# A change to a kernel

A Trainium2 kernel in raw Bass. Each change is traced through the code before it is run; then its result is given, and at the end why.

## The inputs

From the reference program:

~~~python
D_MODEL = 1024
BATCH = 1
SEQ = 1024
DEPTH = 1
SSM_WIDTH = D_MODEL // 2
SSM_GROUP = 16
SSM_GROUPS = SSM_WIDTH // SSM_GROUP
SSM_STATE = 64
N_HEADS = 8
HEAD_DIM = 64
ATTN_WIDTH = N_HEADS * HEAD_DIM
KV_DIM = HEAD_DIM
IDX_HEADS = 4
IDX_DIM = 64
INDEX_TOPK = 256
Q_BLOCK = 128
N_BRANCH = 2
D_FF = -(-8 * D_MODEL // (3 * 256)) * 256
RMS_EPS = 1e-6
DT_MIN = 1e-3
DT_MAX = 1e-1
IN_SIZES = (SSM_WIDTH, ATTN_WIDTH, KV_DIM, KV_DIM, IDX_HEADS * IDX_DIM, IDX_DIM, IDX_HEADS, N_BRANCH * D_MODEL)
IN_COLS = sum(IN_SIZES)
IN_SPLITS = tuple(int(s) for s in np.cumsum(IN_SIZES)[:-1])
DEPTH_2 = 2
SSD_HEAD_DIM = 64
SSD_WIDTH = D_MODEL
SSD_HEADS = SSD_WIDTH // SSD_HEAD_DIM
SSD_GROUPS = 4
SSD_STATE = 128
SSD_CONV = 4
SSD_CHUNK = 128
SSD_CONV_CH = SSD_WIDTH + 2 * SSD_GROUPS * SSD_STATE
DA_QK_DIM = 64
DA_V_DIM = 128
DA_HEADS = D_MODEL // DA_V_DIM
DA_QK_WIDTH = DA_HEADS * 2 * DA_QK_DIM
DA_WIDTH = DA_HEADS * DA_V_DIM
REL_BUCKETS = 32
REL_MAX_DIST = 128
def setup_inputs(seed=0):
    out = dict(first_inputs(seed))
    for name, value in second_inputs(seed + 1).items():
        if name != "x":
            out[name + "_2"] = value
    return out
def setup_inputs(seed=0):
    import zlib
    import numpy as np
    out = dict(_drawn_inputs(seed))
    spreads = {}
    factors = {'norm1_g': 3.127,
     'A_re': 8.0,
     'B_re': 3.105,
     'B_im': 3.172,
     'C_re': 3.15,
     'C_im': 3.205,
     'b_glu': 8.0,
     'q_norm_g': 8.0,
     'k_norm_g': 8.0,
     'idx_k_norm_g': 6.019}
    for name, (base, spread) in spreads.items():
        noise = np.random.default_rng([zlib.crc32(name.encode()), seed]).standard_normal(out[name].shape)
        drawn = base * np.exp(spread * noise) if base else spread * noise
        out[name] = __import__('jax').numpy.asarray(drawn.astype(out[name].dtype))
    for name, factor in factors.items():
        out[name] = (out[name] * factor).astype(out[name].dtype)
    return out
~~~

## The kernel

This version passes the check below. Parts that the changes do not touch are left out, as marked.

~~~python
from contextlib import ExitStack
import numpy as np
import concourse.bass as bass
from concourse import mybir
from concourse.alu_op_type import AluOpType as ALU
F32 = mybir.dt.float32
F32R = mybir.dt.float32r
U32 = mybir.dt.uint32
ACT = mybir.ActivationFunctionType
AX = mybir.AxisListType
P = 128
L = 1024
D = 1024
TT = L // P
KD = D // P
NC = 512
EPS = 1e-6
DMA = 16
HUGE = 1e30
class Place:
# ... lines 21 to 43 left out
        for first, end in runs:
            eng.sem_clear(range(first, end))
        self.cleared, Place.left = self.cleared + Place.left, []
    def sb(self, name, shape, dt=F32, side="left"):
        return self.ctx.enter_context(self.nc.sbuf_tensor(f"{self.tag}_{name}", shape, dt, side=side))
    def ps(self, name, shape, dt=F32):
        return self.ctx.enter_context(self.nc.psum_tensor(f"{self.tag}_{name}", shape, dt))
# ... lines 51 to 56 left out
class Link:
# ... lines 58 to 70 left out
    def end(self, turns):
# ... lines 72 to 111 left out
        at = 0
# ... lines 113 to 173 left out
        self.sa, self.sw = begun.sa + self.more_sa, begun.sw + self.more_sw
# ... lines 175 to 212 left out
def input_norm(nc, tag, x, g, XT, ident, pre, ss):
    with Place(nc, tag) as pl:
# ... lines 215 to 233 left out
        with nc.Block(no_gpsimd_drain=True) as block:
# ... lines 235 to 244 left out
            def _(act):
# ... lines 246 to 248 left out
                def upper(p, k):
                    act.wait_ge(turned, p * KD + k + 1)
                    act.activation(XT[:, 0, k, p * NC:(p + 1) * NC], pT[:, k, :], ACT.Copy,
                                   scale=gc[:, k:k + 1]).then_inc(hi, 1)
# ... lines 253 to 312 left out
S_J = S_GROUPS // 2
# ... lines 314 to 316 left out
S_E, S_CP = 2 * S_J * S_C, 2 * S_J * (S_T + 1) * S_CH
# ... lines 318 to 332 left out
        self.at = {n: self.small[:, i, :] for i, n in enumerate(names)}
# ... lines 334 to 356 left out
def first_projection(nc, tag, XT, segments, pre, ss, kept):
# ... lines 358 to 364 left out
    at, PW, cB, CP, Wn, E = ss.at, ss.PW, ss.cB, ss.CP, ss.Wn, ss.E
# ... lines 366 to 368 left out
    with Place(nc, tag) as pl:
# ... lines 370 to 378 left out
        moved = pl.sem("group_moved")
# ... lines 380 to 559 left out
def reduce_tokens(nc, tag, AT, W, res, out, g, begun, turns=None, XT=None, pre=None, after=()):
# ... lines 561 to 563 left out
    NS = 3
    final = XT is None
    F0 = begun.n
    with Place(nc, tag) as pl:
        a, w = begun.a, begun.w
        sa, sw = begun.sa + begun.spare_sa, begun.sw + begun.spare_sw
        sa = sa + [pl.sb(f"sa{i}", [P, 2, NC], F32R) for i in range(len(sa), NS)]
        sw = sw + [pl.sb(f"sw{i}", [P, 2, D], F32R) for i in range(len(sw), NS)]
# ... lines 572 to 608 left out
        with nc.Block(no_gpsimd_drain=True) as block:
# ... lines 610 to 661 left out
            def _(act):
# ... lines 663 to 670 left out
                def upper(p, k):
                    act.wait_ge(turned, p * KD + k + 1)
                    act.activation(XT[:, 0, k, p * NC:(p + 1) * NC], pT[:, k, :], ACT.Copy,
                                   scale=gc[:, k:k + 1]).then_inc(hi, 1)
# ... lines 675 to 704 left out
            def _(dve):
# ... lines 706 to 722 left out
                def scale(t):
# ... lines 724 to 799 left out
def reduce_tokens_seven(nc, tag, AT, W, res, out, g, begun, turns, X7, W_next):
# ... lines 801 to 803 left out
    NS = 3
    F0 = begun.n
    with Place(nc, tag) as pl:
        a, w = begun.a, begun.w
        sa, sw = X7.sa, X7.sw
# ... lines 809 to 852 left out
        with nc.Block(no_gpsimd_drain=True) as block:
# ... lines 854 to 902 left out
            def _(act):
# ... lines 904 to 911 left out
                def move_early(k):
                    act.wait_ge(turned, k + 1)
                    act.activation(feature(0, k), tokens(pT[:, k, :]), ACT.Copy, scale=gc[:, k:k + 1])
                    act.activation(X7.moving(("B11", "B21")[k // KH], 0, k % KH), pT[:, k, :], ACT.Copy,
                                   scale=gc[:, k:k + 1]).then_inc(early, 1)
# ... lines 917 to 1042 left out
    at = {key: i for i, key in enumerate(order)}
# ... lines 1044 to 1258 left out
def merge_branches(nc, tag, ysT, yaT, Ws, Wa, gT, mT, begun):
    KS = 4
    G = 2 * KD
    with Place(nc, tag) as pl:
# ... lines 1263 to 1273 left out
        first = pl.sem("first_branch_summed")
# ... lines 1275 to 1352 left out
A_H, A_D = 8, 64
I_H = 4
# ... lines 1355 to 1360 left out
def sparse_prepare(nc, tag, p1, gains, F, V, wi, ident, ss, kept):
# ... lines 1362 to 1364 left out
    with Place(nc, tag) as pl:
# ... lines 1366 to 1386 left out
        moved = pl.sem("scan_group_moved")
        out_st = [pl.sem(f"scan_stored{b}") for b in range(B)]
        with nc.Block(no_gpsimd_drain=True) as block:
# ... lines 1390 to 1420 left out
            def _(pool):
# ... lines 1422 to 1426 left out
                for t in range(TT):
# ... lines 1428 to 1431 left out
                    for q0, n, c in ((0, A_H, 0), (A_H, 1, K0 - Q0), (A_H + 1, 1, KI0 - Q0)):
                        v = row[:, s, c:c + n * A_D].rearrange("p (h d) -> p h d", d=A_D)
                        last = pool.tensor_tensor(sq[:, s, q0:q0 + n, :], v, v, ALU.mult)
                    last.then_inc(squared, 1)
            @block.scalar
            def _(act):
# ... lines 1438 to 1446 left out
                for t in range(TT):
# ... lines 1448 to 1454 left out
                    act.activation(wi[:, t:t + 1, :], row[:, s, WI0 - Q0:R].unsqueeze(1), ACT.Copy,
                                   scale=I_H ** -0.5 * A_D ** -0.5).then_inc(copied, 1)
# ... lines 1457 to 1464 left out
            def _(dve):
                link = Link(dve, chain)
                for t in range(TT):
# ... lines 1468 to 1477 left out
                    for q0, n, c, o in ((0, A_H, 0, 0), (A_H, 1, K0 - Q0, 4), (A_H, 1, K0 - Q0, 4.5),
                                        (A_H + 1, 1, KI0 - Q0, 7), (A_H + 1, 1, KI0 - Q0, 7.5)):
                        dst = xs[:, s, :, :].rearrange("p a b -> p (a b)")[:, int(o * P):int(o * P) + n * A_D]
                        last = dve.tensor_tensor(dst.rearrange("p (h d) -> p h d", d=A_D),
# ... lines 1482 to 1490 left out
            def _(pe):
# ... lines 1492 to 1505 left out
                for t in range(TT):
# ... lines 1507 to 1509 left out
                    for k in range(8):
                        last = pe.transpose(pT[:, t % 2, k, :], xs[:, t % 2, k, :], ident[:, :])
                    last.then_inc(turned, 1)
# ... lines 1513 to 1523 left out
def masks_and_gates(nc, tag, F, wi, M, XT, Wg, gT, constants):
# ... lines 1525 to 1528 left out
    NB = len(blocks)
    ON_ACT = (NB - 2, NB - 1)
# ... lines 1531 to 1538 left out
    with Place(nc, tag) as pl:
# ... lines 1540 to 1571 left out
        moved = pl.sem("group_moved")
# ... lines 1573 to 1581 left out
        with nc.Block(no_gpsimd_drain=True) as block:
            @block.sync
            def _(sp):
# ... lines 1585 to 1589 left out
                for c in range(chunks):
                    for g in range(G):
# ... lines 1592 to 1595 left out
                        sp.wait_ge(moved, i + 1)
# ... lines 1597 to 1601 left out
            def _(pe):
# ... lines 1603 to 1613 left out
                for c in range(chunks):
                    s = c % 2
                    pe.wait_ge(split, c + 1)
                    for g in range(G):
                        i, m, h = c * G + g, g // 2, g % 2
                        if i >= B:
                            pe.wait_ge(moved, i - B + 1)
# ... lines 1621 to 1623 left out
            def _(act):
                def evict(i):
# ... lines 1626 to 1628 left out
                    act.activation(stage[:, i % B, :], g_acc[:, i % B, :], ACT.Sigmoid).then_inc(moved, 1)
# ... lines 1630 to 1645 left out
                def mask(j):
                    b, _, upto = tail(j)
                    act.wait_ge(chosen, j + 1)
                    act.activation(M[:, mask_at(blocks[b]):mask_at(blocks[b]) + width[b]], upto, ACT.Copy,
                                   scale=HUGE, bias=-HUGE).then_inc(masked, 1)
# ... lines 1651 to 1663 left out
            def _(dve):
# ... lines 1665 to 1704 left out
                last = slice(ON_ACT[0], NB)
# ... lines 1706 to 1715 left out
                dve.sem_inc(ranked, 1)
# ... lines 1717 to 1761 left out
def attend_and_scan(nc, tag, F, V, M, ident, yT, p1, prm, kept, ysT):
# ... lines 1763 to 1775 left out
    with Place(nc, tag) as pl:
        X = pl.sb("X", [P, 2, 2, L], F32R)
        K = pl.sb("K", [P, 2, L], F32R)
        S = pl.sb("S", [P, 3, L])
        E = pl.sb("E", [P, 2, L])
# ... lines 1781 to 1786 left out
        pE = pl.ps("pE", [P, TT, P])
        pO = pl.ps("pO", [P, 2, P])
# ... lines 1789 to 1803 left out
        CP = s_wide[:, :].rearrange("p (j a n) -> p a j n", a=2, n=P)
# ... lines 1805 to 1814 left out
        moved = pl.sem("exp_moved")
# ... lines 1816 to 1839 left out
        gate = pl.sem("mix_gates_ready")
        gated = pl.sem("mix_gated")
        s_st = pl.sem("scan_output_stored")
        with nc.Block(no_gpsimd_drain=True) as block:
            @block.sync
            def _(sp):
                sp.dma_start(uc, p1[:, 0:S_W].rearrange("(c s) f -> c s f", s=S_T)).then_inc(uc_ld, DMA)
                sp.dma_start(WT, kept["WT"].rearrange("p (a j n) -> p a j n", a=2, n=P)).then_inc(wt_ld, DMA)
                sp.dma_start(s_wide[:, :], kept["E"]).then_inc(e_ld, DMA)
                sp.dma_start(m8, kept["m8"]).then_inc(m8_ld, DMA)
# ... lines 1850 to 1852 left out
                for s in range(S_T):
                    sp.dma_start(MTa[s * S_CH:(s + 1) * S_CH, :, s * S_CH:P],
                                 kept["K"][:, 0:S_GROUPS // 2, 0:P - s * S_CH]).then_inc(mta_ld, DMA)
                sp.wait_ge(zeroed, 2)
                for s in range(S_T):
                    for a in range(2):
                        g = S_GROUPS // 2 + a * S_GROUPS // 4
                        sp.dma_start(MTb[s * S_CH:(s + 1) * S_CH, a, :, s * S_CH:P],
                                     kept["K"][:, g:g + S_GROUPS // 4, 0:P - s * S_CH]).then_inc(mtb_ld, DMA)
# ... lines 1862 to 1904 left out
            def _(pe):
# ... lines 1906 to 1919 left out
                def turn(n):
                    qb, a = n % N // 2, n % 2
                    pe.wait_ge(expd, n + 1)
                    if n:
                        pe.wait_ge(moved, n)
# ... lines 1925 to 1927 left out
                def values(q):
                    qb = q % TT
                    pe.wait_ge(moved, 2 * q + 2)
                    if q:
                        pe.wait_ge(o_out, q)
                    for c in range(qb + 1):
                        mm = pe.matmul(pO[:, :, :].rearrange("p a n -> p (a n)"), V[:, c, :],
                                       ET[:, q % 2, c, :, :].rearrange("p a n -> p (a n)"), start=c == 0, stop=c == qb)
                    mm.then_inc(summed, 1)
# ... lines 1937 to 2018 left out
            def _(dve):
# ... lines 2020 to 2036 left out
                def scan_states():
# ... lines 2038 to 2040 left out
                    for part in range(2):
# ... lines 2042 to 2087 left out
                        dve.sem_inc(scanned, 1)
# ... lines 2089 to 2100 left out
                def gate_output(i):
                    n, h = i // 2, i % 2
                    dve.wait_ge(gate, i + 1)
# ... lines 2104 to 2139 left out
            def _(act):
                def upper_queries(h, cols=slice(0, L)):
# ... lines 2142 to 2144 left out
                    for rows in (slice(0, A_D), slice(A_D, P)):
                        last = act.activation(X[rows, h % 2, 1, cols], F[A_D:P, h, cols], ACT.Copy)
                    last.then_inc(x_hi, 1)
                def exps(n):
# ... lines 2149 to 2153 left out
                    act.activation(E[:, a, 0:wide], S[:, n % 3, 0:wide], ACT.Exp, scale=-1.0, bias=least[:, n % 4, :]).then_inc(expd, 1)
                def move(n):
# ... lines 2156 to 2159 left out
                    act.activation(ET[:, q % 2, 0:qb + 1, a, :], pE[:, 0:qb + 1, :], ACT.Copy).then_inc(moved, 1)
                def keep(q):
# ... lines 2162 to 2167 left out
                    for a in range(2):
                        act.activation(part[a * A_D:(a + 1) * A_D, q % 2, :], pO[A_D:P, a, :], ACT.Copy)
                        last = act.activation(yo[a * A_D:(a + 1) * A_D, qb * P:(qb + 1) * P], pO[0:A_D, a, :], ACT.Copy)
                    last.then_inc(o_out, 1)
# ... lines 2172 to 2195 left out
                for n in range(ITEMS):
# ... lines 2197 to 2211 left out
                    if n == SIGMOID_AT:
                        for i in range(8):
                            act.wait_ge(mix_moved, i + 1)
                            act.activation(mix[:, i, :], mix[:, i, :], ACT.Sigmoid).then_inc(gate, 1)
# ... lines 2216 to 2222 left out
D_H, D_QK, D_V = 8, 64, 128
# ... lines 2224 to 2232 left out
def even_inputs(nc, tag, XT, pre, rest, Wx, Wqk, qkT, Wdt, cw, cb, ident, bcT, xbt, rel_bias, one_hot, skew, far, lam, lam_src, mixer):
# ... lines 2234 to 2244 left out
    at = {key: i for i, key in enumerate(order)}
    R = 5
    FEATURES = X2 // P
    with Place(nc, tag) as pl:
# ... lines 2249 to 2280 left out
        bank = pl.ps("bank", [P, 8, NC])
# ... lines 2282 to 2290 left out
        moved = pl.sem("group_moved")
# ... lines 2292 to 2299 left out
        kept = pl.sem("tokens_moved")
# ... lines 2301 to 2354 left out
        with nc.Block(no_gpsimd_drain=True) as block:
# ... lines 2356 to 2380 left out
            def _(pe):
# ... lines 2382 to 2387 left out
                def turn_steps():
                    pe.wait_ge(dt_mv, 1)
                    pe.wait_ge(row_mv, D_H)
# ... lines 2391 to 2399 left out
                def turn(q):
                    pe.wait_ge(gated, q + 1)
                    if q:
                        pe.wait_ge(kept, q)
# ... lines 2404 to 2406 left out
                for i in range(NA):
# ... lines 2408 to 2410 left out
                    if i >= B:
                        pe.wait_ge(moved, i - B + 1)
# ... lines 2413 to 2424 left out
                for i, (name, c) in enumerate(order):
                    bx, by, bz = banks(c)
                    pe.wait_ge(op_lo, i + 1)
                    if name == "P1" and c == 1:
                        pe.wait_ge(moved, NA)
# ... lines 2430 to 2435 left out
                    if name == "P5":
                        if c == 0:
                            pe.wait_ge(moved, NA)
# ... lines 2439 to 2460 left out
            def _(act):
# ... lines 2462 to 2486 left out
                def gate(q):
                    act.wait_ge(conved, q + 1)
                    act.activation(y[:, q % 2, :], y[:, q % 2, :], ACT.Silu).then_inc(gated, 1)
                def keep(q):
# ... lines 2491 to 2493 left out
                    act.activation(t[:, q % 2, :, :], pT, ACT.Copy).then_inc(kept, 1)
# ... lines 2495 to 2504 left out
                for i in range(NA):
# ... lines 2506 to 2508 left out
                    act.activation(stage[:, i % B, :], bank[:, i % B, :], chunks[i // G][2]).then_inc(moved, 1)
# ... lines 2510 to 2581 left out
            def _(dve):
# ... lines 2583 to 2591 left out
                def put_together():
                    dve.wait_ge(row_mv, D_H)
                    for b in range(B):
                        dve.wait_ge(bias_st[b], D_H // B * DMA)
# ... lines 2596 to 2601 left out
                    dve.sem_inc(whole, 1)
# ... lines 2603 to 2645 left out
                dve.tensor_copy(wide[:, :, :], tab[:, :].unsqueeze(2).to_broadcast([BUCKETS + 1, D_H, P])).then_inc(wided, 1)
# ... lines 2647 to 2714 left out
            def _(pool):
# ... lines 2716 to 2735 left out
                def store_tokens(q):
                    m = tile_of(q)
                    pool.wait_ge(kept, q + 1)
# ... lines 2739 to 2746 left out
                def bias_row(h):
                    pool.wait_ge(row_mv, h + 1)
                    pool.dma_start(skew.rearrange("(p h m) -> p h m", h=D_H, m=SKEW)[:, h, :],
                                   bias_stage[:, h % B, 0:SKEW]).then_inc(bias_st[h % B], DMA)
                for i in range(NA):
                    W, dst, func, col = chunks[i // G]
                    g = i % G
                    pool.wait_ge(moved, i + 1)
                    pool.dma_start(dst[g * P:(g + 1) * P, col:col + NC], stage[:, i % B, :]).then_inc(out_st[i % B], DMA)
                    if 1 <= i <= D_H // 2:
# ... lines 2757 to 2777 left out
                for b in range(B):
                    pool.wait_ge(out_st[b], NA // B * DMA)
                    pool.wait_ge(part_st[b], (NP - CONVED) * 2 * DMA)
                    pool.wait_ge(bias_st[b], D_H // B * DMA)
# ... lines 2782 to 2784 left out
class MixerStart:
# ... lines 2786 to 2819 left out
    def logarithms(self, act):
# ... lines 2821 to 2823 left out
        act.activation(self.work[1], self.work[1], ACT.Exp, scale=-1.0).then_inc(self.exps, 1)
# ... lines 2825 to 2855 left out
class AttentionStart:
    def __init__(self, nc, tag, qkT, vg, skew):
        self.qkT, self.vg, self.skew = qkT, vg, skew
        self.place = pl = Place(nc, tag).__enter__()
        self.near = pl.sb("near", [P, D_H, NEAR], side="right")
        self.X = pl.sb("X", [P, 2, 6, L], F32R, side="right")
        self.VG = [pl.sb("VG0", [P, 2, TT, D_V], side="right")]
# ... lines 2863 to 2866 left out
    def load_near(self, sp):
        n = D_H * SKEW - 1
        ahead = self.skew[P - 1:P - 1 + P * n].rearrange("(p n) -> p n", n=n)
        for h in range(D_H):
# ... lines 2871 to 2889 left out
def ssd_mixer(nc, tag, mixer, attention, xbt, bcT, z, norm_w, ident, yT):
# ... lines 2891 to 2893 left out
    with Place(nc, tag) as pl:
        NS = 3
        X = pl.sb("X", [P, NS, XB2])
# ... lines 2897 to 2906 left out
        YT = pl.sb("YT", [P, 2, KD, P])
# ... lines 2908 to 2948 left out
        with nc.Block(no_gpsimd_drain=True) as block:
            @block.sync
            def _(sp):
# ... lines 2952 to 2967 left out
                def store(c):
                    sp.wait_ge(ev, 2 * c + 2)
                    sp.dma_start(yT[:, c * P:(c + 1) * P].rearrange("(k p) l -> p k l", p=P), YT[:, c % 2, :, :]).then_inc(out_st[c % 2], DMA)
# ... lines 2971 to 2996 left out
            def _(pool):
# ... lines 2998 to 3005 left out
                pool.tensor_copy(unit[:, :], ident[:, :]).then_inc(rounded, 1)
# ... lines 3007 to 3025 left out
            def _(pe):
# ... lines 3027 to 3068 left out
                def turn(c, h):
# ... lines 3070 to 3072 left out
                    for k in range(4):
                        mm = pe.transpose(pT[:, k, :], Y[:, c % 2, (4 * h + k) * P:(4 * h + k + 1) * P], ident[:, :])
# ... lines 3075 to 3097 left out
            def _(act):
# ... lines 3099 to 3114 left out
                def move(c, h):
# ... lines 3116 to 3118 left out
                    act.activation(YT[:, c % 2, 4 * h:4 * h + 4, :], pT[:, :, :], ACT.Copy).then_inc(ev, 1)
# ... lines 3120 to 3139 left out
            def _(dve):
# ... lines 3141 to 3152 left out
                def gate(c):
                    dve.wait_ge(y1, c + 1)
                    dve.wait_ge(z_ld[c % NS], (c // NS + 1) * DMA)
                    dve.tensor_tensor(Y[:, c % 2, :], Y[:, c % 2, :], Z[:, c % NS, :], ALU.mult).then_inc(y2, 1)
# ... lines 3157 to 3167 left out
                for c in range(NCH):
# ... lines 3169 to 3172 left out
                    if c:
                        gate(c - 1)
# ... lines 3175 to 3191 left out
                gate(NCH - 1)
                mean(NCH - 1)
                norm(NCH - 1)
def bucket_one_hot():
    rel = 2 * P - 1 - np.arange(SKEW)
    n = np.maximum(rel, 0)
    exact = BUCKETS // 2
    large = exact + (np.log(np.maximum(n, 1).astype(np.float32) / exact) / np.log(MAX_DIST / exact)
                     * (BUCKETS - exact)).astype(np.int32)
# ... lines 3201 to 3207 stand in the diff
        near, X, VG = start.near, start.X, start.VG
        VG.append(pl.sb("VG1", [P, 2, TT, D_V]))
        near_ld, x_ld, v_ld, g_ld = start.near_ld, start.x_ld, start.v_ld, start.g_ld
        B = pl.sb("B", [P, 2, L])
        S = pl.sb("S", [P, 2, 2, L])
        E = pl.sb("E", [P, 2, 2, L])
# ... lines 3214 to 3216 left out
        O = pl.sb("O", [P, 2, TT, D_V])
        junk = pl.sb("junk", [P, 2, D_V])
        hs = pl.sb("hs", [P, 2, 4, TT])
        YT = pl.sb("YT", [P, TT, P])
        sw = pl.sb("sw", [P, 1])
# ... lines 3222 to 3227 stand in the diff
        logits_done = pl.sem("head_logits_ready")
        passed = pl.sem("passed")
        passed_pool = pl.sem("passed_pool")
        dots = pl.sem("logits_ready")
        masked = pl.sem("logits_biased")
# ... lines 3233 to 3236 left out
        moved = pl.sem("moved")
        summed = pl.sem("values_summed")
        kept = pl.sem("output_kept")
        sqd = pl.sem("output_squared")
# ... lines 3241 to 3243 left out
        hn = pl.sem("head_normed")
        gat = pl.sem("head_gated")
        h_tr = pl.sem("head_transposed")
        h_mv = pl.sem("head_moved")
# ... lines 3248 to 3251 left out
        def heads(eng, body):
            for h in range(D_H):
                body(h, h % 2, h // 2, h == 0, h == D_H - 1)
        with nc.Block(no_gpsimd_drain=True) as block:
            @block.sync
            def _(sp):
                sp.dma_start(sw[:, :], subln.rearrange("(p o) -> p o", o=1), allow_slow_non_contiguous=True).then_inc(w_ld, DMA)
                start.load_values(sp, 1)
                start.load_gates(sp, 1)
                for h in range(2, D_H):
                    sp.wait_ge(summed, (h - 1) * TT + 2)
                    start.load_values(sp, h)
                    sp.wait_ge(gat, h + 1)
                    start.load_gates(sp, h)
                begun.load(sp)
            @block.gpsimd
            def _(pool):
# ... lines 3269 to 3275 stand in the diff
                        pool.sem_inc(yt_free, 1)
                pool.memset(flip[:, :], 0.0).then_inc(zeroed, 1)
                pool.wait_ge(zeroed, 1)
                pool.affine_select(out=flip[:, :], in_=flip[:, :], compare_op=ALU.not_equal, fill=1.0,
                                   base=1 - P, pattern=[[1, P]], channel_multiplier=1).then_inc(flipped, 1)
                pool.wait_ge(flipped, 1)
                for h in range(D_H):
                    if h + 2 < D_H:
                        pool.wait_ge(logits_done, h + 1)
                        start.load_parts(pool, h + 2)
                    store(h)
            @block.tensor
# ... lines 3288 to 3294 stand in the diff
                    for a in range(2):
                        n = h * N + 2 * qb + a
                        pe.wait_ge(masked, n + 1)
                        for c in range(0, (qb + 1) * P, NC):
                            k = min(NC, (qb + 1) * P - c)
                            for part in range(2):
                                mm = pe.matmul(pS[:, a, c // NC, 0:k], X[:, s, a, qb * P:(qb + 1) * P],
                                               X[:, s, 2 + 2 * part + a, c:c + k], start=part == 0, stop=part == 1)
                        mm.then_inc(dots, 1)
# ... lines 3304 to 3314 stand in the diff
                                       start=c == 0, stop=c == qb)
                    mm.then_inc(summed, 1)
                def turn(h, qb):
# ... lines 3318 to 3335 stand in the diff
                        logits(h, s, 0)
                        logits(h, s, 1)
                    for k in range(TT):
                        if k + 2 < TT:
# ... lines 3340 to 3356 stand in the diff
                dve.sem_inc(comb, 2)
                dve.sem_inc(gat, 2)
# ... lines 3359 to 3365 stand in the diff
                    w, m = (qb + 1) * P, h * TT + qb
                    v = mx[:, qb % 4, :, :]
                    if qb == 0:
                        dve.wait_ge(b_in, 2 * (h + 1))
                    for a in range(2):
                        dve.wait_ge(dots, 2 * m + a + 1)
                        dve.wait_ge(expd, 2 * m + a + 1)
                        dve.sem_inc(passed, 1)
# ... lines 3374 to 3387 left out
                def mean(h, s):
                    dve.wait_ge(sqd, (h + 1) * TT + 2)
                    dve.tensor_scalar(hs[:, s, 1, :], hs[:, s, 0, :], 1.0 / D_V, EPS, ALU.mult, ALU.add).then_inc(hm, 1)
                def norm(h, s):
# ... lines 3392 to 3398 stand in the diff
                    if first:
                        bias(h, s, 0)
                    for k in range(TT):
                        if k + 1 < TT:
# ... lines 3403 to 3421 stand in the diff
                act.sem_inc(moved, 1)
                act.sem_inc(sqd, 2)
                act.sem_inc(kept, 2)
                act.sem_inc(h_mv, 1)
                act.wait_ge(sw_in, 1)
                def keep(h, s, qb):
# ... lines 3428 to 3434 stand in the diff
                        act.wait_ge(masked, 2 + (h - 1) * N)
                    act.activation(B[:, s, 0:L - NEAR].unsqueeze(1),
                                   far[:, h:h + 1].unsqueeze(2).to_broadcast([P, 1, L - NEAR]), ACT.Copy).then_inc(b_in, 1)
                    act.activation(B[:, s, L - NEAR:L].unsqueeze(1), near[:, h:h + 1, :], ACT.Copy).then_inc(b_in, 1)
                def exps(h, qb):
                    m, w = h * TT + qb, (qb + 1) * P
                    act.wait_ge(comb, m + 1)
                    for a in range(2):
                        act.wait_ge(masked, 2 * m + a + 3)
                        act.activation(E[:, qb % 2, a, 0:w], S[:, qb % 2, a, 0:w], ACT.Exp, scale=-1.0, bias=mx[:, qb % 4, a, 0:1],
                                       accum_out=mx[:, qb % 4, a, 2:3]).then_inc(expd, 1)
                def move(h, qb):
# ... lines 3447 to 3449 left out
                    act.activation(ET[:, qb % 2, 0:qb + 1, :], pE[:, 0:qb + 1, :], ACT.Copy).then_inc(moved, 1)
                def squares(h, s, qb):
                    m = h * TT + qb
                    act.wait_ge(kept, m + 3)
                    act.wait_ge(sqd, m + 1)
                    act.activation(junk[:, qb % 2, :], O[:, s, qb, :], ACT.Square, accum_out=hs[:, s, 0, qb:qb + 1]).then_inc(sqd, 1)
# ... lines 3456 to 3467 stand in the diff
                        set_bias(h, s)
                        exps(h, 0)
                    for k in range(TT):
                        if k + 1 < TT:
# ... lines 3472 to 3489 stand in the diff
                heads(act, body)
# ... lines 3491 to 3498 stand in the diff
LEVELS = 7
HALVES = [P >> (i + 1) for i in range(LEVELS)]
SUBS = LEVELS + 2
HP = P // 2
# ... lines 3503 to 3512 left out
def odd_recurrence(nc, tag, XT, W, lower, masks, norm_w, ident, yT, pre, begun, KE):
    C = TT
# ... lines 3515 to 3535 left out
    for n in range(-1, R_H + 2):
        A, B, Cs, Pn = kind(n)
        for half in range(2):
            if Cs:
                turns["O", n - 2, half] = len(turns)
# ... lines 3541 to 3543 left out
    with Place(nc, tag) as pl:
# ... lines 3545 to 3551 left out
        F = pl.sb("F", [P, 3, L])
# ... lines 3553 to 3561 left out
        O = pl.sb("O", [P, 2, C, R_D])
        junk = pl.sb("junk", [P, 2, R_D])
        hs = pl.sb("hs", [P, 2, 4, C])
        YT = pl.sb("YT", [P, C, P])
# ... lines 3566 to 3568 left out
        pO = pl.ps("pO", [P, 2, NC])
        pS = pO[:, :, 2 * R_D:3 * R_D]
# ... lines 3571 to 3579 left out
        moved = pl.sem("group_moved")
# ... lines 3581 to 3589 left out
        at = pl.sem("weights_taken")
# ... lines 3591 to 3598 left out
        sqd = pl.sem("output_squared")
# ... lines 3600 to 3602 left out
        hn = pl.sem("head_normed")
# ... lines 3604 to 3622 left out
        with nc.Block(no_gpsimd_drain=True) as block:
            @block.sync
            def _(sp):
# ... lines 3626 to 3639 left out
                def step(n, j):
# ... lines 3641 to 3644 left out
                    if Cs and j == 6:
                        sp.wait_ge(tm, turns["O", n - 2, 1] + 1)
                        sp.dma_start(yT[(n - 2) * P:(n - 1) * P, :], YT[:, :, :].rearrange("p c t -> p (c t)")
                                     ).then_inc(out_st, DMA)
                        if n < R_H + 1:
                            sp.wait_ge(out_st, (n - 1) * DMA)
                            sp.sem_inc(yt_free, 1)
# ... lines 3652 to 3657 left out
            def _(pe):
                def group(g):
# ... lines 3660 to 3663 left out
                    if g >= 2:
                        pe.wait_ge(moved, g - 1)
# ... lines 3666 to 3675 left out
                def turn(key, of):
# ... lines 3677 to 3679 left out
                    for c in range(4):
                        mm = pe.transpose(pK[:, c, :], of(4 * key[2] + c), ident[:, :])
                    mm.then_inc(tr, 1)
                def step(n, j):
# ... lines 3684 to 3708 left out
                    if B:
                        i = m * C + j
                        if j == 0:
                            pe.wait_ge(moved, 4 * ig_chunk(m) + 4)
# ... lines 3713 to 3715 left out
                        if i >= 2:
                            pe.wait_ge(sqd, i - 1)
# ... lines 3718 to 3720 left out
                        mm = pe.matmul(pO[:, j % 2, 0:R_D], AT[:, sb, j, :], V[:, sb, j, :], start=True, stop=j == 0)
                        if j:
                            pe.wait_ge(su, m * (C - 1) + j)
                            mm = pe.matmul(pO[:, j % 2, 0:R_D], F[:, m % 3, j * P:(j + 1) * P], ST[:, :], start=False, stop=True)
                        mm.then_inc(ch, 1)
                    if Cs and j in (3, 4):
                        pe.wait_ge(hg, n - 1)
                        turn(("O", n - 2, j - 3), lambda c: O[:, s, c, :])
# ... lines 3729 to 3733 left out
            def _(dve):
# ... lines 3735 to 3765 left out
                def step(n, j):
                    A, B, Cs, Pn = kind(n)
                    m, s, sb = n - 1, n % 2, 1 - n % 2
                    if Cs and j == 0:
                        dve.wait_ge(sqd, (n - 1) * C)
# ... lines 3771 to 3774 left out
                        dve.tensor_tensor(O[:, s, :, :], O[:, s, :, :], hs[:, s, 3, :].unsqueeze(2).to_broadcast([P, C, R_D]),
                                          ALU.mult).then_inc(hn, 1)
# ... lines 3777 to 3793 left out
                    if A and j < LEVELS:
                        h = HALVES[j]
                        dve.wait_ge(es, n * LEVELS + j + 1)
                        for e in range(2):
                            for w, x, u in ((1, Q, 1 - e), (0, KK, e)):
                                d = factors(n, j, w)[:, :, :, u, :]
                                last = dve.tensor_tensor(d, sides(x[:, s, :], h)[:, :, e, :, u, :], d, ALU.mult)
                        last.then_inc(qk, 1)
# ... lines 3802 to 3805 left out
                    if B:
# ... lines 3807 to 3814 left out
                        if j == 0 and m >= 2:
                            dve.wait_ge(tr, turns["O", m - 2, 1] + 1)
                        dve.tensor_copy(O[:, sb, j, :], pO[:, j % 2, 0:R_D]).then_inc(om, 1)
# ... lines 3818 to 3823 left out
            def _(act):
# ... lines 3825 to 3827 left out
                def evict(g):
# ... lines 3829 to 3831 left out
                    if what == 0:
# ... lines 3833 to 3839 left out
                        act.activation(dst, acc[:, g % 2, :], ACT.Copy).then_inc(moved, 1)
                    else:
# ... lines 3842 to 3846 left out
                        act.activation(G[:, h % 2, 2 * q:2 * q + 2, :], a[:, :, R_D:CW], ACT.Copy).then_inc(moved, 1)
                def move(key, dst):
                    k = turns[key]
                    act.wait_ge(tr, k + 1)
                    if key[0] == "O":
                        act.activation(dst[:, 0::2, :], pK[:, 0::2, :], ACT.Copy, scale=nw[:, :])
                        act.activation(dst[:, 1::2, ::-1], pK[:, 1::2, :], ACT.Copy, scale=nw[:, :]).then_inc(tm, 1)
                    else:
                        act.activation(dst, pK[:, :, :], ACT.Copy).then_inc(tm, 1)
                def step(n, j):
# ... lines 3857 to 3879 left out
                    if Pn and j == 4:
                        h = n + 1
                        act.wait_ge(moved, 4 * qf_chunk(h) + 4)
# ... lines 3883 to 3886 left out
                    if not Pn and j == 4 and n >= 1 and n - 1 < R_H:
                        act.wait_ge(moved, 4 * ig_chunk(n - 1) + 4)
# ... lines 3889 to 3895 left out
                    if Cs and j in (3, 4):
# ... lines 3897 to 3899 left out
                        move(("O", n - 2, half), YT[:, 4 * half:4 * half + 4, :])
# ... lines 3901 to 3903 left out
                    if B:
                        i = m * C + j
                        act.wait_ge(om, i + 1)
                        if i >= 2:
                            act.wait_ge(sqd, i - 1)
                        act.activation(junk[:, j % 2, :], pO[:, j % 2, 0:R_D], ACT.Square,
                                       accum_out=hs[:, sb, 0, j:j + 1]).then_inc(sqd, 1)
                items(step, begin)
            @block.gpsimd
            def _(pool):
# ... lines 3914 to 3926 left out
                def exponents(n, j):
# ... lines 3928 to 3931 left out
                    for e in range(2):
# ... lines 3933 to 3935 left out
                        last = pool.tensor_tensor(factors(n, j, 0)[:, :, :, e, :], mid, b[:, :, :, e, :], ALU.subtract)
                    last.then_inc(ds, 1)
                def step(n, j):
# ... lines 3939 to 3942 left out
                    if A and j == 0:
                        if n:
                            pool.wait_ge(tr, turns["K", n - 1, 1] + 1)
                        for e in range(2):
                            b, edge = parity(BB[:, s, :], e), (P - 1) * (1 - e)
                            last = pool.tensor_tensor(parity(KE[:, :], e), b[:, :, edge:edge + 1].to_broadcast([P, C // 2, P]), b,
                                                      ALU.subtract)
                        last.then_inc(bl, 1)
                    if Cs and j == 1:
                        pool.wait_ge(hn, n - 1)
                        pool.wait_ge(sg, n)
                        pool.tensor_tensor(O[:, s, :, :], O[:, s, :, :], G[:, s, :, :], ALU.mult).then_inc(hg, 1)
# ... lines 3955 to 3969 left out
def build_program(nc, a, out):
# ... lines 3971 to 3973 left out
    kept = {"E": scratch("scan_decays", P, S_E), "m8": scratch("scan_radius", P, S_J), "CP": scratch("scan_out", P, S_CP),
# ... lines 3975 to 3981 left out
    vg, skew = scratch("v_g", L, 2 * D), scratch("skew", P * D_H * SKEW)
# ... lines 3983 to 3985 left out
    with ExitStack() as ctx:
        ident = ctx.enter_context(nc.sbuf_tensor("ident", [P, P], F32))
        make_identity(nc, ident)
        s5 = {n: a[n][0] for n in ("D_skip", "w_glu", "b_glu")}
        w = a["w_in"][0]
        with ExitStack() as first:
            XT = first.enter_context(nc.sbuf_tensor("l0_XT", [P, 2, KD, L], F32R, side="right"))
            late = Place(nc, "l0s").__enter__()
            with Place(nc, "l0w") as pw:
                pre = FirstChunk(pw, NC, [w[:, 0:NC]])
                ss = StateSpace(pw, late, a["s_parameters"])
                input_norm(nc, "l0_norm", a["x"][0], a["norm1_g"][0], XT, ident, pre, ss)
                first_projection(nc, "in", XT, ((w[:, 0:2 * NC], p1[:, 0:2 * NC], False, ACT.Copy),
                                                (w[:, 2 * NC:WI0 + I_H], p1[:, 2 * NC:WI0 + I_H], False, ACT.Copy)), pre,
                                 ss, kept)
            with Place(nc, "att") as pa:
                F = pa.sb("F", [P, 8, L])
# ... lines 4003 to 4005 left out
                sparse_prepare(nc, "ap", p1, (a["q_norm_g"][0], a["k_norm_g"][0], a["idx_k_norm_g"][0]), F, V, wi, ident, ss, kept)
# ... lines 4007 to 4009 left out
                first.close()
                attend_and_scan(nc, "aa", F, V, M, ident, yaT, p1, s5, kept, ysT)
# ... lines 4012 to 4014 left out
        with Place(nc, "ffn") as pl:
            chunks = a["w_ffn_gate"].shape[2] // P
            X7 = SevenProducts(pl, begun, following, [a[n][0][:, 0:P] for n in ("w_ffn_gate", "w_ffn_up")], chunks)
            reduce_tokens_seven(nc, "out1", mT, a["w_out"][0], a["x"][0], x1, a["norm2_g"][0], begun, (ident, ident), X7,
                                [a[n][0][:, P:2 * P] for n in ("w_ffn_gate", "w_ffn_up")])
            out1_first, begun = begun, following
            begun.spare_sa, begun.spare_sw = out1_first.sa, out1_first.sw
# ... lines 4022 to 4024 left out
        far = dif.sb("far", [P, D_H])
        lam = dif.sb("lam", [P, 1])
        flip = dif.sb("flip", [P, P])
        with Place(nc, "l1") as pl:
            XT = pl.sb("XT", [P, 2, KD, L], F32R)
            pre = FirstChunk(pl, NC, [e[:, Z_AT:Z_AT + NC]])
            reduce_tokens(nc, "down", hT, a["w_ffn_down"][0], x1, x2, a["norm_w_2"][0], begun, (ident, ident), XT, pre, stored)
# ... lines 4032 to 4034 left out
            even_inputs(nc, "even", XT, pre, (
# ... lines 4036 to 4039 left out
                a["conv_w_2"][0], a["conv_b_2"][0], ident, bcT, xbt, a["rel_bias_2"], a["one_hot"], skew,
# ... lines 4041 to 4043 left out
        ssd_mixer(nc, "ssd", mixer, attention, xbt, bcT, z, a["ssd_norm_w_2"][0], ident, yT[0:X2, :])
        stored = diff_attend(nc, "da", attention, far, lam, a["subln_w_2"][0], ident, flip, yT[X2:X2 + D, :], begun)
        attention.close()
        o = a["odd_w_in_2"][0]
        with Place(nc, "l2") as pl:
            XT = pl.sb("XT", [P, 2, KD, L], F32R)
            pre = FirstChunk(pl, 2 * P, [o[:, 0:P], o[:, R_W:R_W + P]])
            reduce_tokens(nc, "out2", yT, a["even_w_out_2"][0], x2, x3, a["norm_w_2"][1], begun, (ident, flip), XT, pre, stored)
            begun.close()
            mixer.close()
            KE = pl.sb("KE", [P, L])
            w_room = pre.raw[:, :, :].rearrange("p k n -> p (k n)").rearrange("p (a n) -> p a n", a=2)
            begun = FirstItems(nc, "out3_first", yhT, a["odd_w_out_2"][0], 2, (XT, w_room, KE[:, :].rearrange("p (a n) -> p a n", a=2)))
            stored = odd_recurrence(nc, "hg", XT, o, a["hgrn_lower_bounds_2"], a["level_masks"], a["hgrn_norm_w_2"][0], ident,
# ... lines 4058 to 4085 left out
~~~

## The check

Each version is built for the chip and then run in the instruction-level simulator with its race detector on. The run must end, and the outputs must be finite and agree with the reference within bounds. A version can fail by a data race, a semaphore race, a deadlock, NaN or inf, wrong values, a read of memory that it has not written, or a refusal by the build. The simulator fills memory that was never written with NaN and refuses most reads of bytes that still belong to an earlier tile.

## Change 1, to the kernel above

~~~diff
--- before.py
+++ after.py
@@ -3201,7 +3201,8 @@
     bucket = np.where(n < exact, n, np.minimum(large, BUCKETS - 1))
     bucket = np.where(rel < 0, BUCKETS, bucket)
     return (bucket[None, :] == np.arange(BUCKETS + 1)[:, None]).astype(np.float32)
-GATE_STEP, TURN_STEPS = 3, (3, 4)
+BIAS_STEP, GATE_STEP, NORM_STEP, TURN_STEPS = 0, 1, 3, (4, 5, 6)
+TURN_TILES = ((0, 3), (3, 6), (6, 8))
 def diff_attend(nc, tag, start, far, lam, subln, ident, flip, yT, begun):
     N = 2 * TT
     with Place(nc, tag) as pl:
@@ -3222,6 +3223,8 @@
         pS = pl.ps("pS", [P, 2, 2, NC])
         pE = pl.ps("pE", [P, TT, P])
         pO = pl.ps("pO", [P, 2, NC])
+        pH = pO[:, :, D_V:NC].rearrange("p b (k n) -> p b k n", n=P)
+        PIECES = len(TURN_TILES)
         w_ld = pl.sem("weight_loaded")
         sw_in = pl.sem("weight_scaled")
         b_in = pl.sem("bias_ready")
@@ -3269,7 +3272,7 @@
                 pl.clear_left(pool)
                 pool.sem_inc(yt_free, 1)
                 def store(h):
-                    pool.wait_ge(h_mv, 2 * h + 3)
+                    pool.wait_ge(h_mv, (h + 1) * PIECES + 1)
                     pool.dma_start(yT[bass.ds(h * P, P), :], YT[:, :, :].rearrange("p a b -> p (a b)")).then_inc(out_st, DMA)
                     if h + 1 < D_H:
                         pool.wait_ge(out_st, (h + 1) * DMA)
@@ -3288,7 +3291,7 @@
             def _(pe):
                 pe.sem_inc(turned, 2)
                 pe.sem_inc(summed, 2)
-                pe.sem_inc(h_tr, 4)
+                pe.sem_inc(h_tr, 2 * PIECES)
                 def logits(h, s, qb):
                     if qb == 0:
                         pe.wait_ge(x_ld[s], (h // 2 + 1) * 6 * DMA)
@@ -3304,11 +3307,13 @@
                     if qb == TT - 1:
                         pe.wait_ge(dots, (h + 1) * N)
                         pe.sem_inc(logits_done, 1)
-                def values(h, s, r, qb):
+                def values(h, s, r, qb, first=False):
                     m = h * TT + qb
                     if qb == 0:
                         pe.wait_ge(v_ld[s], (r + 1) * DMA)
                     pe.wait_ge(moved, m + 2)
+                    if qb - 1 in TURN_STEPS and not first:
+                        pe.wait_ge(h_mv, (h - 1) * PIECES + TURN_STEPS.index(qb - 1) + 2)
                     pe.wait_ge(kept, m + 1)
                     for c in range(qb + 1):
                         mm = pe.matmul(pO[:, qb % 2, 0:D_V], ET[:, qb % 2, c, :], VG[s][:, 0, c, :],
@@ -3318,18 +3323,16 @@
                     m = h * TT + qb
                     pe.wait_ge(comb, m + 3)
                     pe.wait_ge(moved, m + 1)
-                    if qb == TT // 2:
-                        pe.wait_ge(h_mv, 2 * h + 1)
                     for c in range(qb + 1):
                         mm = pe.transpose(pE[:, c, :], W[:, qb % 2, c * P:(c + 1) * P], ident[:, :])
                     mm.then_inc(turned, 1)
-                def turn_head(h, s, i):
-                    pe.wait_ge(gat, h + 3)
-                    pe.wait_ge(h_mv, 2 * h + i + 1)
-                    if i == 0:
-                        pe.wait_ge(moved, (h + 1) * TT + 1)
-                    for c in range(TT // 2):
-                        mm = pe.transpose(pE[:, TT // 2 + c, :], O[:, s, i * (TT // 2) + c, :], ident[:, :])
+                def turn_head(h, s, i, b):
+                    pe.wait_ge(hn, h + 1)
+                    if i >= 2:
+                        pe.wait_ge(h_mv, h * PIECES + i)
+                    at, end = TURN_TILES[i]
+                    for c in range(at, end):
+                        mm = pe.transpose(pH[:, b, c - at, :], O[:, s, c, :], ident[:, :])
                     mm.then_inc(h_tr, 1)
                 def body(h, s, r, first, last):
                     if first:
@@ -3340,17 +3343,19 @@
                             logits(h, s, k + 2)
                         elif not last:
                             logits(h + 1, 1 - s, k + 2 - TT)
+                        if k in TURN_STEPS and not first:
+                            pe.wait_ge(kept, h * TT + k)
+                            turn_head(h - 1, 1 - s, TURN_STEPS.index(k), (k - 1) % 2)
                         if k > 0:
-                            values(h, s, r, k - 1)
+                            values(h, s, r, k - 1, first)
                         elif not first:
-                            values(h - 1, 1 - s, r if s else r - 1, TT - 1)
-                        if k in TURN_STEPS and not first:
-                            turn_head(h - 1, 1 - s, TURN_STEPS.index(k))
+                            values(h - 1, 1 - s, r if s else r - 1, TT - 1, h == 1)
                         turn(h, k)
                 heads(pe, body)
                 values(D_H - 1, 1, (D_H - 1) // 2, TT - 1)
-                turn_head(D_H - 1, 1, 0)
-                turn_head(D_H - 1, 1, 1)
+                pe.wait_ge(kept, D_H * TT + 2)
+                for i in range(PIECES):
+                    turn_head(D_H - 1, 1, i, i % 2)
             @block.vector
             def _(dve):
                 dve.sem_inc(masked, 2)
@@ -3359,7 +3364,7 @@
                 dve.wait_ge(w_ld, DMA)
                 dve.tensor_scalar(sw[:, :], sw[:, :], 1.0 - LAM_INIT, None, ALU.mult).then_inc(sw_in, 1)
                 def gate(h, s):
-                    dve.wait_ge(hn, h + 1)
+                    dve.wait_ge(sqd, (h + 1) * TT + 2)
                     dve.wait_ge(g_ld[s], (h // 2 + 1) * DMA)
                     dve.tensor_tensor(O[:, s, :, :], O[:, s, :, :], VG[s][:, 1, :, :], ALU.mult).then_inc(gat, 1)
                 def bias(h, s, qb):
@@ -3392,7 +3397,7 @@
                     dve.wait_ge(hr, h + 1)
                     dve.reciprocal(hs[:, s, 3, :], hs[:, s, 2, :]).then_inc(hi, 1)
                     dve.wait_ge(hi, h + 1)
-                    dve.wait_ge(kept, (h + 1) * TT + 2)
+                    dve.wait_ge(gat, h + 3)
                     dve.tensor_tensor(O[:, s, :, :], O[:, s, :, :], hs[:, s, 3, :].unsqueeze(2).to_broadcast([P, TT, D_V]),
                                       ALU.mult).then_inc(hn, 1)
                 def body(h, s, r, first, last):
@@ -3403,19 +3408,18 @@
                             bias(h, s, k + 1)
                         elif not last:
                             bias(h + 1, 1 - s, 0)
-                        if k == GATE_STEP and not first:
-                            gate(h - 1, 1 - s)
                         combine(h, k)
                         if k == 5 and last:
                             begun.subtract(dve)
-                        if k == 1 and not first:
+                        if k == GATE_STEP and not first:
                             mean(h - 1, 1 - s)
-                        if k == 2 and not first:
+                            gate(h - 1, 1 - s)
+                        if k == NORM_STEP and not first:
                             norm(h - 1, 1 - s)
                 heads(dve, body)
                 mean(D_H - 1, 1)
+                gate(D_H - 1, 1)
                 norm(D_H - 1, 1)
-                gate(D_H - 1, 1)
             @block.scalar
             def _(act):
                 act.sem_inc(expd, 4)
@@ -3428,7 +3432,7 @@
                     act.wait_ge(summed, h * TT + qb + 3)
                     act.wait_ge(inv, 2 * (h * TT + qb) + 2)
                     if qb == 0:
-                        act.wait_ge(h_tr, 2 * h + 2)
+                        act.wait_ge(h_tr, (h + 1) * PIECES)
                     act.activation(O[:, s, qb, :], pO[:, qb % 2, 0:D_V], ACT.Copy, scale=mx[:, qb % 4, 0, 3:4]).then_inc(kept, 1)
                 def set_bias(h, s):
                     if h >= 2:
@@ -3456,12 +3460,12 @@
                 def root(h, s):
                     act.wait_ge(hm, h + 1)
                     act.activation(hs[:, s, 2, :], hs[:, s, 1, :], ACT.Sqrt).then_inc(hr, 1)
-                def move_head(h, i):
-                    act.wait_ge(h_tr, 2 * h + i + 5)
+                def move_head(h, i, b):
+                    act.wait_ge(h_tr, (h + 2) * PIECES + i + 1)
                     if i == 0:
                         act.wait_ge(yt_free, h + 1)
-                    at = i * (TT // 2)
-                    act.activation(YT[:, at:at + TT // 2, :], pE[:, TT // 2:TT, :], ACT.Copy, scale=sw[:, :]).then_inc(h_mv, 1)
+                    at, end = TURN_TILES[i]
+                    act.activation(YT[:, at:end, :], pH[:, b, 0:end - at, :], ACT.Copy, scale=sw[:, :]).then_inc(h_mv, 1)
                 def body(h, s, r, first, last):
                     if first:
                         act.wait_ge(near_ld, D_H * DMA)
@@ -3472,18 +3476,18 @@
                             exps(h, k + 1)
                         elif not last:
                             exps(h + 1, 0)
-                        if k in TURN_STEPS and not first:
-                            move_head(h - 1, TURN_STEPS.index(k))
                         move(h, k)
                         if k > 0:
                             keep(h, s, k - 1)
+                            if k in TURN_STEPS and not first:
+                                move_head(h - 1, TURN_STEPS.index(k), (k - 1) % 2)
                             squares(h, s, k - 1)
                         elif not first:
                             keep(h - 1, 1 - s, TT - 1)
                             squares(h - 1, 1 - s, TT - 1)
                         if k == 1 and not first:
                             root(h - 1, 1 - s)
-                        if k == 3 and not last:
+                        if k == BIAS_STEP and not last:
                             set_bias(h + 1, 1 - s)
                         if k == 4 and last:
                             begun.round(act)
@@ -3491,8 +3495,8 @@
                 keep(D_H - 1, 1, TT - 1)
                 squares(D_H - 1, 1, TT - 1)
                 root(D_H - 1, 1)
-                move_head(D_H - 1, 0)
-                move_head(D_H - 1, 1)
+                for i in range(PIECES):
+                    move_head(D_H - 1, i, i % 2)
     return [(out_st, D_H * DMA)]
 R_H, R_D = 16, 128
 R_W = R_H * R_D
~~~

### Trace

1. The diff, in order:
- Constants: BIAS_STEP 0, GATE_STEP 1, NORM_STEP 3, TURN_STEPS (4,5,6), TURN_TILES of 3, 3 and 2 tiles.
- pH: a view of pO columns 128 to 511, three tiles per bank in both banks; PIECES = 3.
- Pool store: new `h_mv` threshold.
- PE: `h_tr` seed 6; `values` gains a `first` flag and an `h_mv` wait; `turn` loses its `h_mv` wait; `turn_head` writes pH instead of pE; it now precedes `values`.
- DVE: gate before norm, with waits on `sqd` and `gat`; steps moved.
- ACT: `keep` threshold on `h_tr`, `move_head` reads pH after `keep`, `set_bias` at step 0, tail of three pieces.

2. Shape of pH. pO is `[P, 2, NC]` fp32, so each index b is one 2 KiB bank. `pO[:, :, D_V:NC]` has 384 columns, which is 3 tiles of 128. Pieces (0,3), (3,6), (6,8) use 3, 3 and 2 tiles and cover all eight token tiles. Each transpose output is [128,128] inside one bank. ACT reads fp32 PSUM and writes YT in SBUF, both legal. PSUM allocation does not grow.

3. Semaphore seeds. `h_tr` starts at 6, and each head adds 3. `move_head(h,i)` waits `(h + 2) * PIECES + i + 1`, so exactly 3h+i+1 real turns: its own turn. `keep` at qb 0 waits `(h + 1) * PIECES`, so 3(h-1) real turns, heads 0 to h-2. That is the previous user of O[:, s]. For h=0 and h=1 the waits are 3 and 6, met by the seed. `h_mv` starts at 1; `store(h)` waits 3(h+1)+1, so all three pieces of head h. All agree.

4. Can a turn overwrite pO data still being read? At body h, step k, the turn goes to bank (k-1)%2 after `pe.wait_ge(kept, h * TT + k)`. `kept` is seeded 2, so h*8+k-2 keeps are done, the last being (h,k-3). For k=4 that is keep(h,1), bank 1, the bank being written. For k=5 it is (h,2), bank 0; for k=6, (h,3), bank 1. Other keeps in flight use the other bank, so the Trainium skill's bank-collision rule is respected.

5. Can `move_head` meet a PE write in its bank? After the turn, PE runs `values(h,k-1)` in the same bank, columns 0 to 127. ACT runs `keep(h,k-1)`, which waits for that value's `summed`, and only then `move_head`. So PE has finished that bank. The next PE writes there:
- values(h,k+1) at step k+2: `qb - 1 in TURN_STEPS` holds, and it waits `(h - 1) * PIECES + index + 2`. Minus the seed, that is 3(h-1)+index+1 moves: exactly that piece.
- turn_head piece 2 at step 6 reuses bank 1 before values(h,5). It waits `h' * PIECES + 2` with h'=h-1, so 3(h-1)+1 moves: piece 0 is out.

Values (h,7) runs in the next body at step 0, waiting for piece 2 (index 2). For head 0 the flag is `h == 1`, true, and no wait is made because no turn ran in body 0. Head 7's final call leaves the flag false and needs h_mv 22, which is 21 moves, heads 0 to 6. Closed.

6. Does values' start flag destroy the transposes? The flag clears has_written over the whole bank. The Trainium skill's PSUM page says bits, not data, are cleared, and old bytes stay readable. Transposes need no accumulation afterwards. In the other direction, a transpose might clear bits of an open value group, but the turn is issued before the group's first matmul, and the previous groups in both banks have ended their loops. MATMULs complete in program order on PE. No sum is broken.

7. Tail. `kept >= 66` means all 64 keeps. Pieces go to banks 0, 1, 0; the third waits h_mv 23, which is 22 moves, so piece 0 of head 7 is out. ACT reads the banks in the same order. ACT does keep, squares, root, moves; DVE does mean, gate, norm; PE waits hn 8. Each feeds the next.

8. Gate and norm swap. `gate(h)` waits `sqd >= (h+1)*TT+2`, seed 2, so all squares of head h have read the ungated O; each square waited on its keep (`kept, m + 3`). So gate's read-modify-write of O is ordered after the keeps and the squares. `norm` waits `gat >= h+3`, seed 2, so gate h has completed before its multiply. PE's `turn_head` waits `hn >= h+1`, and hn has no seed among the initial DVE increments. The mean square still comes from the ungated values and the two multiplies commute up to rounding. The SP reload of gates waits `gat >= h+1`, so gates through h-2 are done, which is the slot's last reader.

9. Removed pE waits. `turn` lost its h_mv wait at qb 4. That guarded pE's upper half against `move_head`, which no longer touches pE. `moved >= m+1` (seed 1) still orders each turn after the previous `move`. No pE user remains unguarded.

10. Does the earlier `set_bias` overwrite B too soon? At head h step 0 it writes B[:, 1-s] for head h+1, after `masked >= 2 + h*N` when h >= 1: all biases of heads 0 to h-1. Head h-1 was that slot's last user. At h=0 it writes slot 1, unused. Bias (h+1,0) waits b_in 2(h+2), incremented by ACT in FIFO order. DVE reaches the needed count before body h starts. Closed.

11. Deadlock, steady body h:
- ACT 0 does exps(h,1), move(h,0), keep(h-1,7), squares(h-1,7). PE 0 issues values(h-1,7) before turn(h,0), so both are available.
- DVE 1 finishes combine(h,1), then mean and gate with `sqd` from ACT 0. `root` at ACT 1 takes `hm`.
- DVE 3 does norm with `hr` from ACT 1 and `gat` from DVE 1. PE 4's turn waits hn. DVE 3's bias(h,4) needs dots from PE 2, so there is no circle back to PE 4. Combine's left-out lines are not altered.
- ACT 4 does move(h,4), keep(h,3), move_head piece 0; PE 6 waits for it. PE 7 waits on ACT 5's move, and the next PE 0 on ACT 6's. ACT 5 and 6 need only PE 5 and 6.
- `yt_free` for head h-1 needs store(h-2), whose moves ended in the previous body. Pool's load_parts for later heads still precedes their logits at steps 6 and 7.

No cycle appears.

12. YT: move piece 0 waits `yt_free >= h+1`, given after the preceding store's full `out_st` count. Pieces 1 and 2 follow on the same FIFO engine. Slices 0:3, 3:6, 6:8 fill all of YT before the store.

13. Weighing: no fault was found. The riskiest new access is ACT's read of pH in a bank that value matmuls also use; it is closed by `pe.wait_ge(h_mv, (h - 1) * PIECES + TURN_STEPS.index(qb - 1) + 2)` and by keep preceding move_head. The forecast is a pass, the residue being lines left out, such as combine.

Verdict before the run: it passes the check (chance of passing: 88 in 100).

### Result

The version passed the check. It also gave the right result on a Trainium2 chip.

## Why change 1 passed

A near version failed with a data race:

~~~text
PsumBankConflict: PSUM bank conflict (core 0): PE WRITE(da_pO) and the earlier Activation READ(da_pO) both use PSUM bank 7, partitions 0-31, and nothing orders them: the earlier instruction is Activation instruction #1589 and engine PE is only synchronized with Activation instructions through #1588.
Prior Instruction I-23690 : ACT Activation wait:S[da_YT_free]>=1 out=[dt.float32@da_YT_set:[[1024, 128], [1, 384]]] in=[dt.float32@da_pO_set+640:[[1024, 128], [1, 384]], 0, dt.float32@da_sw_set:[[1, 128], [1, 1]], 0] func=ActivationFunctionType.Copy  update:S[da_head_moved]++1
[cut]
~~~

From that version to this one:

~~~diff
--- before.py
+++ after.py
@@ -3329,4 +3329,6 @@
                 def turn_head(h, s, i, b):
                     pe.wait_ge(hn, h + 1)
+                    if i >= 2:
+                        pe.wait_ge(h_mv, h * PIECES + i)
                     at, end = TURN_TILES[i]
                     for c in range(at, end):
@@ -3354,6 +3356,4 @@
                 pe.wait_ge(kept, D_H * TT + 2)
                 for i in range(PIECES):
-                    if i == 2:
-                        pe.wait_ge(h_mv, (D_H - 1) * PIECES + 2)
                     turn_head(D_H - 1, 1, i, i % 2)
             @block.vector
~~~

The weak point is bank 1 of `pO`. Piece 0 of a finished head is turned into it at step 4, and piece 2 at step 6. In between, ACT's `move_head` must read piece 0. In `turn_head`, `pe.wait_ge(h_mv, h * PIECES + i)` under `if i >= 2` holds piece 2 back: for head 0 it needs 2, which less the seed of 1 is one move, piece 0.

The near version lacked that wait inside `turn_head`. At body 1, step 6, PE waited `kept >= 14`, or 12 real keeps, ending with keep(1,3). On ACT the next pO read is `move_head` piece 0, issued directly after that keep.

The message fits: an ACT copy of 384 columns from offset 640 (bank index 1, column 128) waits `da_YT_free>=1`, so it is head 0, piece 0. PE was synchronized only through #1588, and the read is #1589. The PE write is not printed; it is likely piece 2's transpose, because the later `values` in that bank waits for the move. The rule comes from the message and from the Trainium skill's PSUM page: two engines may not touch one bank and quadrant at the same time, even in disjoint columns.

The trace in hindsight. The forecast was right. Step 5 decided it, with "so 3(h-1)+1 moves: piece 0 is out": 3 × 0 + 1 = 1 for head 0, the order that the near version lacked.

Step 11 is false in "ACT 5 and 6 need only PE 5 and 6": `exps` at those steps also waits on DVE's `comb` and `masked`, and `keep` on `inv`. The absence of a cycle still stands.

Step 13 credits the wait in `values` and `keep` preceding `move_head`; the near version's diff leaves both in place, and it still raced. The line that matters most is the wait in `turn_head`.

Step 11 leaves out combine's hidden lines; the pass settles that doubt for this run.

To carry over. When transposes are moved into the spare columns of PSUM banks that another loop also uses, check that each reuse of a bank that is to come after the last read of the transposed piece waits for that read, and not only for the last read of the other columns.
